# A change to a kernel

A Trainium2 kernel in raw Bass. Each change is traced through the code before it is run; then its result is given, and at the end why.

## The inputs

From the reference program:

~~~python
D_MODEL = 1024
BATCH = 1
SEQ = 1024
DEPTH = 1
DEC_BATCH = 1
DEC_SEQ = 256
PAST_LEN = 128
D_MIX = D_MODEL
HEAD_DIM = 64
D_ATTN = D_MIX // 2
N_HEADS = D_ATTN // HEAD_DIM
N_KV_HEADS = 2
Q_PER_KV = N_HEADS // N_KV_HEADS
D_KV = N_KV_HEADS * HEAD_DIM
D_CONV = D_MIX - D_ATTN
CONV_WIDTH = 31
CONV_PAD = CONV_WIDTH // 2
D_IN = D_ATTN + 2 * D_KV + 2 * D_CONV
N_EXPERTS = 16
CAPACITY_FACTOR = 2
D_EXPERT = D_MODEL
GRID_W = 64
ROPE_THETA = 10000.0
ROPE_AXIS_DIM = HEAD_DIM // 2
Q_BLOCK = 128
EPS = 1e-6
kernel_name = "hybrid_conformer_axialgqa_ec_moe_encoder"
_drawn_inputs = setup_inputs
def setup_inputs(seed: int = 0) -> dict:
    key = jax.random.key(seed)
    ks = jax.random.split(key, 24)
    f32 = jnp.float32
    nrm = lambda k, shape, sc: jax.random.normal(k, shape, f32) * sc
    D = D_MODEL
    return {
        "x_prompt": nrm(ks[0], (BATCH, SEQ, D), 1.0),
        "x_sample": nrm(ks[1], (DEC_BATCH, DEC_SEQ, D), 1.0),
        "c_prompt": nrm(ks[2], (BATCH, D), 1.0),
        "c_sample": nrm(ks[3], (DEC_BATCH, D), 1.0),
        "ada_w": nrm(ks[4], (DEPTH, D, 6 * D), 0.5 * D ** -0.5),
        "ada_b": nrm(ks[5], (DEPTH, 6 * D), 0.02),
        "norm_mix": 1.0 + nrm(ks[6], (DEPTH, D), 0.05),
        "w_in": nrm(ks[7], (DEPTH, D, D_IN), D ** -0.5),
        "q_norm": 1.0 + nrm(ks[8], (DEPTH, HEAD_DIM), 0.05),
        "k_norm": 1.0 + nrm(ks[9], (DEPTH, HEAD_DIM), 0.05),
        "conv_w": nrm(ks[10], (DEPTH, CONV_WIDTH, 1, D_CONV), CONV_WIDTH ** -0.5),
        "conv_b": nrm(ks[11], (DEPTH, D_CONV), 0.02),
        "conv_ln_g": 1.0 + nrm(ks[12], (DEPTH, D_CONV), 0.05),
        "conv_ln_b": nrm(ks[13], (DEPTH, D_CONV), 0.02),
        "w_out": nrm(ks[14], (DEPTH, D_MIX, D), D_MIX ** -0.5),
        "norm_ffn": 1.0 + nrm(ks[15], (DEPTH, D), 0.05),
        "w_router": nrm(ks[16], (DEPTH, D, N_EXPERTS), D ** -0.5),
        "w_gate": nrm(ks[17], (DEPTH, N_EXPERTS, D, D_EXPERT), D ** -0.5),
        "w_up": nrm(ks[18], (DEPTH, N_EXPERTS, D, D_EXPERT), D ** -0.5),
        "w_down": nrm(ks[19], (DEPTH, N_EXPERTS, D_EXPERT, D), D_EXPERT ** -0.5),
    }
def setup_inputs(seed=0):
    import zlib
    import numpy as np
    out = dict(_drawn_inputs(seed))
    spreads = {}
    factors = {'ada_b': 3.94,
     'norm_mix': 6.786,
     'q_norm': 8.0,
     'k_norm': 8.0,
     'conv_b': 8.0,
     'conv_ln_g': 7.046,
     'conv_ln_b': 8.0,
     'norm_ffn': 5.212}
    for name, (base, spread) in spreads.items():
        noise = np.random.default_rng([zlib.crc32(name.encode()), seed]).standard_normal(out[name].shape)
        drawn = base * np.exp(spread * noise) if base else spread * noise
        out[name] = __import__('jax').numpy.asarray(drawn.astype(out[name].dtype))
    for name, factor in factors.items():
        out[name] = (out[name] * factor).astype(out[name].dtype)
    return out
~~~

## The kernel

This version passes the check below. Parts that the changes do not touch are left out, as marked.

~~~python
from contextlib import ExitStack
import numpy as np
import concourse.bass as bass
from concourse import mybir
F32 = mybir.dt.float32
F32R = mybir.dt.float32r
U32 = mybir.dt.uint32
ACT = mybir.ActivationFunctionType
ALU = mybir.AluOpType
AX = mybir.AxisListType
P = 128
D = 1024
KC = D // P
SP_TOK, SS_TOK = 1024, 256
TOK = SP_TOK + SS_TOK
NT = TOK // P
NPAIR = NT // 2
# ... lines 18 to 20 left out
QPK = NH // NKV
# ... lines 22 to 24 left out
CC = DC // P
TAPS = 31
# ... lines 27 to 29 left out
NE = 16
CAP_P = 2 * SP_TOK // NE
CAP_S = 2 * SS_TOK // NE
CAP = CAP_P + CAP_S
EPS = 1e-6
LOWEST = -1.0
# ... lines 36 to 43 left out
SHIFT1, SCALE1, GATE1, SHIFT2, SCALE2, GATE2 = (i * KC for i in range(6))
ADA_BLOCK = 512
STRIP = 32
ADA_SETS = ((SHIFT1, 4), (GATE1, 4), (SCALE2, 4))
ROW_C, ROW_NMIX, ROW_NFFN, ROW_CB, ROW_LG, ROW_LB, ROW_AB = 0, 16, 24, 32, 36, 40, 44
ROWS = ROW_AB + 48
def encoder_layer(nc, x_p, x_s, c_p, c_s, ada_w, ada_b, norm_mix, w_in, q_norm, k_norm, conv_w, conv_b,
                  ln_g, ln_b, w_out, norm_ffn, w_router, w_gate, w_up, w_down, rope_cos, rope_sin,
                  y_p, y_s):
    xn_p = nc.dram_tensor("xn_prompt", (SP_TOK, D), F32).ap()
    xn_s = nc.dram_tensor("xn_sample", (SS_TOK, D), F32).ap()
    base = 16512
    small = base
    Z1 = small + 16384
    Z2 = Z1 + 81920
    Z3 = Z2 + 93184
    at = {"small": small}
    def put(name, shape, dt, offset):
        return nc.alloc_sbuf_tensor_at(name, shape, dt, offset=offset)
    def keep(name, shape, dt=F32):
        n = int(np.prod(shape[1:])) * 4
        t = put(name, shape, dt, at["small"])
        at["small"] += (n + 31) // 32 * 32
        assert at["small"] <= Z1
        return t
    ident = keep("ident", [P, P])
    ones = keep("ones", [P, P])
    cols = keep("cols", [P, ROWS])
    taps = keep("taps", [P, CC, TAPS])
    silu_pad = keep("silu_pad", [P, KC, STRIP])
# ... lines 74 to 82 stand in the diff
    negmax = keep("negmax", [P, 4])
    pick = keep("pick", [P, NE])
    eps_col = keep("eps_col", [P, 1])
    g_top_p = keep("g_top_p", [P, NE])
    g_top_s = keep("g_top_s", [P, NE])
    i_top_p = keep("i_top_p", [P, NE], U32)
    i_top_s = keep("i_top_s", [P, NE], U32)
    i_row_s = keep("i_row_s", [P, NE], U32)
    i_now = keep("i_now", [P, 4], U32)
# ... lines 92 to 136 left out
    x1 = put("x1", [P, 2, D], F32, Z1 + 40960)
    xn2 = put("xn2", [P, 2, D], F32, Z1 + 49152)
    h2_t = put("h2_t", [P, KC, 2 * P], F32, Z2 + 65536)
    w_hi = put("w_hi", [P, KC, D], F32R, Z2)
    w_lo = put("w_lo", [P, KC, D], F32R, Z1)
    s_hi = put("s_hi", [P, 2, KC, P], F32R, Z2 + 73728)
    mix_lo = put("mix_lo", [P, CC, TOK], F32R, Z1 + 57344)
    c_lo = [put(f"c_lo{i}", [P, CC, n], F32R, c_at[i]) for i, (_, n) in enumerate(SPANS)]
    logits_t = put("logits_t", [P, TOK], F32, Z2 + 81920)
    assert NE <= STRIP
    router = silu_pad
    HALF = SP_TOK // 2
# ... lines 149 to 167 stand in the diff
    raw = [put(f"raw{i}", [P, KC, D], F32, o) for i, o in enumerate((Z1, Z2, Z2 + 32768))]
    low = [put(f"low{i}", [P, KC, D], F32R, o) for i, o in enumerate((Z1, Z2, Z2 + 32768))]
    high_at = [Z1 + 57344 + 4096 * i for i in range(5)] + [Z1 + 32768 + 4096 * i for i in range(6)] + [Z1 + 77824]
    high = [put(f"high{i}", [P, D], F32R, o) for i, o in enumerate(high_at)]
    assert len(high) == RING
    xg_p = put("xg_p", [CAP_P, D], F32, Z3)
    xg_s = put("xg_s", [CAP_S, D], F32, Z3 + 4096)
# ... lines 175 to 177 left out
    gate2_p = put("gate2_p", [P, D], F32, Z3 + 16384)
# ... lines 179 to 187 left out
    gate2_s = put("gate2_s", [P, D // 4], F32, at["small"])
    bias_rows = put("bias_rows", [8, D // 4], F32, at["small"] + 8192)
    assert at["small"] + 8192 + D <= Z1
    with ExitStack() as ctx:
        two = [ctx.enter_context(nc.psum_tensor(f"banks{2 * i}", [P, 2, 512], F32)) for i in range(4)]
        def bank(k):
            return two[k // 2][:, k % 2, :]
        def sem(name):
            return ctx.enter_context(nc.semaphore(name))
        rows_loaded = sem("rows_loaded")
        gains_loaded = sem("gains_loaded")
        router_loaded = sem("router_loaded")
# ... lines 200 to 220 left out
        x_root = sem("x_root")
        x_recip = sem("x_recip")
# ... lines 223 to 268 left out
        mix_ready = sem("mix_ready")
        mix_gated = sem("mix_gated")
        x1_ready = sem("x1_ready")
        x1_squared = sem("x1_squared")
# ... lines 273 to 278 stand in the diff
        t2_free = [sem(f"t2_free{i}") for i in range(2)]
# ... lines 280 to 286 stand in the diff
        router_inv = sem("router_inv")
        aff_ready = sem("aff_ready")
# ... lines 289 to 295 stand in the diff
        top_copied = sem("top_copied")
        top_flipped = sem("top_flipped")
        idx_chosen = sem("idx_chosen")
        top_turned = sem("top_turned")
# ... lines 300 to 302 left out
        gathered_p = sem("gathered_p")
        gathered_s = sem("gathered_s")
# ... lines 305 to 327 left out
        gate2_made = sem("gate2_made")
        gate2_ready = sem("gate2_ready")
# ... lines 330 to 339 left out
        for p in range(1, NPAIR + 1):
            if p > 1:
                order(("q", p - 2, 0), 3)
                order(("q", p - 2, 1), 3)
            if p < NPAIR:
# ... lines 345 to 350 stand in the diff
            return (p + NPAIR - 1) % NPAIR
        def tile(q):
            return 2 * pair(q // 2) + q % 2
        def x_rows(p):
            src = x_s[0] if group(p) else x_p[0, 2 * P * p:2 * P * (p + 1), :]
            return src.rearrange("(a q) d -> q a d", q=P)
        def a_cols(p):
            return A_SAMPLE if group(p) else A_PROMPT + 2 * P * p
# ... lines 359 to 378 left out
        def _(sp):
# ... lines 380 to 426 left out
            sp.dma_start(w_out_sb[:, :, :], w_out[0].rearrange("(k q) n -> q k n", q=P)).then_inc(w_out_loaded, 16)
# ... lines 428 to 430 left out
            def load_gate_up(e, h, before=None):
                for i in range(KC // 2):
                    if before is not None:
                        sp.wait_ge(chunk_used, before + KC * h + 2 * i + 2)
                    pair = slice(2 * i, 2 * i + 2)
                    sp.dma_start(raw[h][:, pair, 0:D // 2], gate_view[e, h, :, pair, :]).then_inc(raw_loaded[2 * h + i // 2], 16)
                    sp.dma_start(raw[h][:, pair, D // 2:D], up_view[e, h, :, pair, :]).then_inc(raw_loaded[2 * h + i // 2], 16)
            def load_down(e, before=None):
                for i in range(KC // 2):
                    if before is not None:
                        sp.wait_ge(chunk_used, before + 2 * KC + 2 * i + 2)
                    pair = slice(2 * i, 2 * i + 2)
                    sp.dma_start(raw[2][:, pair, :], down_view[e, :, pair, :]).then_inc(raw_loaded[4 + i // 2], 16)
            for p in range(NPAIR):
                if p == 0:
                    sp.wait_ge(mixed, STEPS)
# ... lines 447 to 464 stand in the diff
                load_gate_up(e, 0, before)
                load_gate_up(e, 1, before)
                load_down(e, before)
        @block.gpsimd
        def _(pool):
            pool.memset(ident[:, :], 0.0).then_inc(ident_made, 1)
            pool.memset(ones[:, :], 1.0).then_inc(fills_made, 1)
            pool.memset(eps_col[:, :], EPS).then_inc(fills_made, 1)
# ... lines 473 to 477 left out
            pool.tensor_tensor(pick[:, :], ident[:, 0:NE], ident[:, STRIP:STRIP + NE], ALU.add).then_inc(pick_made, 1)
            for j in range(2, 4):
                pool.wait_ge(pick_made, j - 1)
                pool.tensor_tensor(pick[:, :], pick[:, :], ident[:, STRIP * j:STRIP * j + NE], ALU.add).then_inc(pick_made, 1)
            pool.memset(a_t[:, :, 0:A_PROMPT], 0.0).then_inc(fills_made, 1)
            pool.memset(a_t[:, :, A_PROMPT + SP_TOK:A_SAMPLE], 0.0).then_inc(fills_made, 1)
            pool.memset(a_t[:, :, A_SAMPLE + SS_TOK:A_ROW], 0.0).then_inc(fills_made, 1)
            pool.wait_ge(fills_made, 5)
            for j in range(4):
                if j:
                    pool.wait_ge(strip_no_made, j)
                pool.memset(strip_no[STRIP * j:STRIP * (j + 1), :], float(j)).then_inc(strip_no_made, 1)
# ... lines 490 to 494 left out
            for q in range(NT):
# ... lines 496 to 499 left out
                pool.tensor_tensor(sq[:, :, :], qk[a][:, :, :], qk[a][:, :, :], ALU.mult).then_inc(sq_ready, 1)
# ... lines 501 to 504 left out
                for b in range(2):
                    for g, h0, nh in ((0, 0, NH), (1, NH, NKV)):
                        t = tab[:, g:g + 1, :, b].to_broadcast([P, nh, HD // 2])
                        last = pool.tensor_tensor(out[:, h0:h0 + nh, :, b], even[:, h0:h0 + nh, :, 1 - b], t, ALU.mult)
# ... lines 509 to 520 stand in the diff
                pool.wait_ge(idx_copied, n)
                pool.sem_inc(pool_steps, 1)
                pool.indirect_dma_start(xg_s[:, :], None, xn_s, bass.IndirectOffsetOnAxis(i_now[0:CAP_S, 1:2], axis=0)).then_inc(gathered_s, 16)
                pool.indirect_dma_start(xg_p[:, :], None, xn_p, bass.IndirectOffsetOnAxis(i_now[:, 0:1], axis=0)).then_inc(gathered_p, 16)
            pool.wait_ge(fills_made, 5)
            for a in range(2):
                pool.wait_ge(xn_stored[a], 16 * NPAIR)
                pool.wait_ge(y_stored[a], 16 * NPAIR)
            pool.sem_inc(ye_free, 1)
            pool.wait_ge(top_ready, 3)
            pool.tensor_copy(i_now[0:CAP_S, 1:2], i_top_s[0:CAP_S, 0:1]).then_inc(idx_copied, 1)
            pool.wait_ge(idx_copied, 1)
            pool.indirect_dma_start(xg_s[:, :], None, xn_s, bass.IndirectOffsetOnAxis(i_now[0:CAP_S, 1:2], axis=0)).then_inc(gathered_s, 16)
# ... lines 534 to 536 left out
            pool.indirect_dma_start(xg_p[:, :], None, xn_p, bass.IndirectOffsetOnAxis(i_now[:, 0:1], axis=0)).then_inc(gathered_p, 16)
# ... lines 538 to 560 left out
        def _(act):
# ... lines 562 to 565 left out
            def copy_rows(s):
# ... lines 567 to 572 left out
                act.activation(mod_rows[0:r, :], bank(2)[0:r, :], ACT.Copy).then_inc(rows_copied, 1)
            def square_x(p):
                act.wait_ge(x_loaded, 16 * (p + 1))
                if p:
                    act.wait_ge(x_recip, p)
# ... lines 578 to 584 stand in the diff
                for c in range(2):
                    k = 2 * i + c
                    last = act.activation(h_t[:, (p + 1) % 2, k, :], bank(n % 2)[:, 256 * c:256 * (c + 1)], ACT.Identity,
                                          scale=a1[:, k, group(pair(p)):group(pair(p)) + 1],
                                          bias=mod[:, SHIFT1 + k, group(pair(p)):group(pair(p)) + 1])
# ... lines 590 to 663 left out
            def silu_span(s):
                for c in range(CC):
                    act.wait_ge(scaled, CC * s + c + 1)
                    act.activation(c_t[s][:, c, :], c_t[s][:, c, :], ACT.Silu, scale=cols[:, ROW_LG + c:ROW_LG + c + 1],
                                   bias=cols[:, ROW_LB + c:ROW_LB + c + 1]).then_inc(conv_out, 1)
# ... lines 669 to 682 left out
            def exponent(n, h, nk):
# ... lines 684 to 686 left out
                act.activation(probs[:, h % 2, 0:P * nk], two[h % 2][:, :, :].rearrange("p b n -> p (b n)")[:, 0:P * nk], ACT.Exp,
                               bias=negmax[:, h:h + 1], accum_out=sums[:, n // QPK % 2, h:h + 1]).then_inc(probs_ready, 1)
# ... lines 689 to 743 left out
            root(2)
            silu_span(2)
            def norm2(q):
                a = q % 2
# ... lines 748 to 771 stand in the diff
            tile_high(2)
# ... lines 773 to 796 stand in the diff
                act.wait_ge(chunk_used, STREAM * e + c + 1)
                act.activation(high[c % RING][:, :], raw[ph][:, k, :], ACT.Copy).then_inc(hi_ready, 1)
            def silu_strips(e, h):
                act.wait_ge(strips_done, STREAM * e + KC * (h + 1))
                act.activation(sil_s[2 * CAP_S:4 * CAP_S, h, :], bank(6)[0:2 * CAP_S, 256 * h:256 * h + 256], ACT.Silu).then_inc(sil_s_ready, 1)
# ... lines 802 to 804 left out
            def hid_high(e, h):
                act.wait_ge(hid_turned, 2 * e + h + 1)
                act.activation(hid_hi[:, 4 * h:4 * h + 4, :], bank(7).rearrange("p (k q) -> p k q", k=4), ACT.Copy).then_inc(hid_hi_ready, 1)
            def strips_hid(e):
                act.wait_ge(hs_turned, e + 1)
                act.activation(hs_t[:, :, :], bank(7)[:, 0:KC * CAP_S].rearrange("p (k q) -> p k q", k=KC), ACT.Copy).then_inc(hs_copied, 1)
            def strips_x(e):
                act.wait_ge(xs_turned, e + 1)
                for k in range(KC):
                    last = act.activation(xs_t[:, k, :], bank(7)[:, CAP_S * k:CAP_S * (k + 1)], ACT.Identity,
                                          scale=a2[:, k, 1:2], bias=mod[:, SHIFT2 + k, 1:2])
# ... lines 816 to 864 left out
        def _(pe):
# ... lines 866 to 989 left out
            def mod_row(out, row, bias_row, c, n):
                m = out.shape[0]
                pe.matmul(out, ident[:, row:row + 1].to_broadcast([P, m]), mod_rows[:, c:c + n], start=True, stop=False)
                for i in range(n // 256):
                    last = pe.matmul(out[:, 256 * i:256 * (i + 1)], ident[0:8, bias_row + i:bias_row + i + 1].to_broadcast([8, m]),
                                     bias_rows[:, :], start=False, stop=(i == n // 256 - 1))
                return last
            def gate_row(n):
                g, half = n // 2, n % 2
# ... lines 999 to 1027 left out
            def scores(n):
                j, t, t0, nk, _ = steps[n // QPK]
# ... lines 1030 to 1032 left out
                k0 = P * t0
# ... lines 1034 to 1048 left out
            def weigh(s, pair):
                j, t, t0, nk, _ = steps[s]
# ... lines 1051 to 1083 left out
                        weigh(s, 0)
            weigh(STEPS - 1, 1)
            turn_inv(STEPS - 1)
            mean(2)
# ... lines 1088 to 1108 stand in the diff
                        pe.wait_ge(t2_free[n % 2], n // 2)
# ... lines 1110 to 1125 stand in the diff
                pe.wait_ge(logits_copied, p + 1)
                for t in range(2 * p, 2 * p + 2):
                    i = 2 * (t % HT) + t // HT if t < 2 * HT else t
                    last = pe.matmul(bank(7)[:, NE * i:NE * (i + 1)], logits_t[:, P * t:P * (t + 1)], pick[:, :], start=True, stop=True)
                return last
            pe.wait_ge(w_lo_ready, KC)
# ... lines 1132 to 1186 stand in the diff
            pe.matmul(bank(4)[:, 0:2 * NE], flip[:, :], top_sb[:, :, LOW2:RANKED], start=True, stop=True).then_inc(top_flipped, 1)
            def chunk(e, c, s_hi_k, s_lo_k, b):
                ph, k = c // KC, c % KC
                w_high, w_low = high[c % RING], low[ph][:, k, :]
                pe.wait_ge(hi_ready, STREAM * e + c + 1)
                for h in range(2):
                    half = slice(512 * h, 512 * h + 512)
                    pe.matmul(bank(b + h), s_hi_k, w_high[:, half], start=(k == 0), stop=False)
                    pe.matmul(bank(b + h), s_lo_k, w_high[:, half], start=False, stop=False)
                pe.wait_ge(lo_ready, STREAM * e + c + 1)
                for h in range(2):
                    half = slice(512 * h, 512 * h + 512)
# ... lines 1199 to 1292 left out
        def _(dve):
# ... lines 1294 to 1296 left out
            def make_tables():
                dve.wait_ge(gains_loaded, 64)
                dve.tensor_scalar(gains[:, 0, :], gains[:, 0, :], HD ** -0.5, None, ALU.mult).then_inc(gains_scaled, 1)
                dve.wait_ge(gains_scaled, 1)
                dve.tensor_scalar(ngains[:, :, :], gains[:, :, :], -1.0, None, ALU.mult).then_inc(gains_scaled, 1)
                dve.wait_ge(gains_scaled, 2)
                for g in range(2):
# ... lines 1304 to 1307 left out
                    def over_tiles(v):
                        return v.unsqueeze(1).to_broadcast([P, 8, HD // 2])
                    for b in range(2):
                        dve.tensor_tensor(out_c[:, :, :, b], cos_sb[:, :, :], over_tiles(gain[:, :, b]), ALU.mult).then_inc(tables_ready, 1)
                    dve.tensor_tensor(out_s[:, :, :, 0], sin_sb[:, :, :], over_tiles(ngain[:, :, 1]), ALU.mult).then_inc(tables_ready, 1)
# ... lines 1313 to 1319 stand in the diff
            norm_x(0)
            dve.wait_ge(rows_turned, 1)
            dve.wait_ge(cols_ready, 2)
            def mod_cols(s, turned=7):
                c0, nb = ADA_SETS[s]
                for j in range(nb):
                    c = c0 + 4 * j
                    bias = cols[:, ROW_AB + c:ROW_AB + c + 4].unsqueeze(2).to_broadcast([P, 4, 2])
# ... lines 1328 to 1332 left out
            def scale_of(out, norm_row, scale_col):
                gain = cols[:, norm_row:norm_row + KC].unsqueeze(2).to_broadcast([P, KC, 2])
                dve.scalar_tensor_tensor(out=out[:, :, :], in0=mod[:, scale_col:scale_col + KC, :], scalar=1.0, in1=gain,
                                         op0=ALU.add, op1=ALU.mult).then_inc(scale_ready, 1)
# ... lines 1337 to 1462 left out
            AHEAD = 7
# ... lines 1464 to 1483 left out
            def tile_low(q):
                dve.wait_ge(s_hi_ready, q + 1)
                attn, conv = tile_parts(mix_t, c_t, q)
                attn_lo, conv_lo = tile_parts(mix_lo, c_lo, q)
                dve.tensor_tensor(attn_lo, attn, s_hi[:, q % 2, 0:CC, :].bitcast(F32), ALU.subtract)
                dve.tensor_tensor(conv_lo, conv, s_hi[:, q % 2, CC:KC, :].bitcast(F32), ALU.subtract).then_inc(s_lo_ready, 1)
# ... lines 1490 to 1503 left out
            LATE = CC * (TAPS - AHEAD)
# ... lines 1505 to 1530 left out
            tile_low(0)
            tile_low(1)
            def gate_mix(q):
                a = q % 2
# ... lines 1535 to 1584 stand in the diff
                dve.wait_ge(router_sum, g + 1)
# ... lines 1586 to 1634 stand in the diff
            dve.tensor_scalar(i_row_s[:, :], bank(0)[:, NE:2 * NE], 4.0, strip_no[:, 0:1], ALU.mult, ALU.add).then_inc(top_ready, 1)
            dve.tensor_copy(i_top_s[0:CAP_S, 0:NE], bank(0)[0:CAP_S, NE:2 * NE]).then_inc(top_ready, 1)
            dve.wait_ge(top_turned, 2)
            dve.tensor_copy(top_sb[:, :, :], bank(1)[:, 0:2 * RANKED].rearrange("p (i e) -> p i e", i=2)).then_inc(top_copied, 1)
# ... lines 1639 to 1642 left out
            dve.scalar_tensor_tensor(out=idx_step[:, :], in0=top_sb[:, 1, 0:NE], scalar=float(-HALF), in1=second[:, 1, :],
                                     op0=ALU.add, op1=ALU.subtract).then_inc(idx_chosen, 1)
            dve.tensor_tensor(g_top_p[:, 0:NE], top_sb[:, 0, 0:NE], second[:, 0, :], ALU.max).then_inc(top_ready, 1)
            dve.wait_ge(idx_chosen, 2)
            dve.tensor_tensor(idx_step[:, :], idx_step[:, :], from_low[:, :], ALU.mult).then_inc(idx_chosen, 1)
            dve.wait_ge(idx_chosen, 3)
            dve.scalar_tensor_tensor(out=i_top_p[:, 0:NE], in0=second[:, 1, :], scalar=float(HALF), in1=idx_step[:, :],
                                     op0=ALU.add, op1=ALU.add).then_inc(top_ready, 1)
# ... lines 1651 to 1672 left out
            def up_rows(e, h):
                dve.wait_ge(sil_ready, 2 * e + h + 1)
                half = slice(512 * h, 512 * h + 512)
# ... lines 1676 to 1686 left out
            def y_rows(e):
                dve.wait_ge(chunk_used, RING + STREAM * e + STREAM)
                for h in range(2):
                    half = slice(512 * h, 512 * h + 512)
# ... lines 1691 to 1750 left out
        args.append(nc.dram_tensor(name, a.shape, mybir.dt.from_np(a.dtype), kind="ExternalInput").ap())
    for name, shape in (("out_prompt", (1, SP_TOK, D)), ("out_sample", (1, SS_TOK, D))):
        args.append(nc.dram_tensor(name, shape, F32, kind="ExternalOutput").ap())
# ... lines 1754 to 1756 left out
~~~

## The check

Each version is built for the chip and then run in the instruction-level simulator with its race detector on. The run must end, and the outputs must be finite and agree with the reference within bounds. A version can fail by a data race, a semaphore race, a deadlock, NaN or inf, wrong values, a read of memory that it has not written, or a refusal by the build. The simulator fills memory that was never written with NaN and refuses most reads of bytes that still belong to an earlier tile. The race detector takes semaphore waits and drains, with what follows from them, as order. Queue order serves between TensorE's matmuls and transposes, except in the row-tile case below; on another engine it does not order a compute instruction's write after an earlier compute instruction's read, whatever the distance. It also counts as data races, when nothing orders them, two engines on one PSUM bank and 32-partition quadrant, reads included; two matmuls from different row tiles of one tiling mode into one bank and quadrant; and two Pool instructions in which different Q7 cores both read or both write the same 16 partitions, the cores being counted from each operand's start partition. A wait on an engine's compute instruction covers its earlier compute instructions. Most reads of SBUF or PSUM bytes last written under another tensor's name are refused, padding included.

## Change 1, to the kernel above

~~~diff
--- before.py
+++ after.py
@@ -74,9 +74,9 @@
     mod = keep("mod", [P, 6 * KC, 2])
     a1 = keep("a1", [P, KC, 2])
     a2 = keep("a2", [P, KC, 2])
-    ss_x = keep("ss_x", [P, 2])
-    rt_x = keep("rt_x", [P, 2])
-    rs_x = keep("rs_x", [P, 2])
+    ss_x = keep("ss_x", [P, NT])
+    rt_x = keep("rt_x", [P, NT])
+    rs_x = keep("rs_x", [P, NT])
     ss_q = keep("ss_q", [P, 2, 10])
     rt_q = keep("rt_q", [P, 2, 10])
     rs_q = keep("rs_q", [P, 2, 10])
@@ -149,19 +149,21 @@
     HT = HALF // P
     LOW2 = 32
     RANKED = LOW2 + NE
-    aff_h = put("aff_h", [P, HT, 3, NE], F32, Z2 + 87040)
-    aff_r = put("aff_r", [P, SS_TOK // P, NE], F32, Z2 + 87808)
-    aff_p = put("aff_p", [RANKED, HALF], F32, Z1 + 77824)
+    FILLED = 2 * LOW2
+    JOINT = FILLED + NE
+    JOINT_FROM = (CAP_P - CAP_S) // 8
+    aff_h = put("aff_h", [P, HT, 4, NE], F32, Z2 + 87040)
+    aff_r = put("aff_r", [P, SS_TOK // P, NE], F32, Z2 + 90112)
+    aff_p = put("aff_p", [JOINT, HALF], F32, Z1 + 77824)
+    router_p = put("router_p", [P, KC, STRIP], F32, Z2 + 88064)
+    router_b = put("router_b", [P, KC, 2, NE], F32, Z2 + 81920)
     flip = put("flip", [P, P], F32, Z3 + 20480)
     top_sb = put("top_sb", [P, 2, RANKED], F32, Z2 + 91648)
     from_low = put("from_low", [P, NE], F32, Z2 + 92032)
     idx_step = put("idx_step", [P, NE], F32, Z2 + 92096)
-    aff_s = put("aff_s", [NE, SS_TOK], F32, Z2 + 88064)
-    top_p = put("top_p", [RANKED, 2, CAP_P], F32, Z2 + 89088)
-    top_s = put("top_s", [NE, 1, CAP_S], F32, Z2 + 90112)
+    top_p = put("top_p", [JOINT, 2, CAP_P], F32, Z2 + 89088)
     top_s4 = put("top_s4", [NE, 2, 4, CAP_S], F32, Z2 + 92160)
-    idx_p = put("idx_p", [RANKED, CAP_P], U32, Z2 + 90624)
-    idx_s = put("idx_s", [NE, CAP_S], U32, Z2 + 91136)
+    idx_p = put("idx_p", [JOINT, CAP_P], U32, Z2 + 90624)
     NPH = 3
     STREAM = NPH * KC
     RING = STREAM // 2
@@ -273,6 +275,9 @@
         x1_root = sem("x1_root")
         x1_recip = sem("x1_recip")
         xn2_ready = sem("xn2_ready")
+        xn2_late = sem("xn2_late")
+        router_split = sem("router_split")
+        bias_made = sem("bias_made")
         y_stored = [sem(f"y_stored{a}") for a in range(2)]
         xn_stored = [sem(f"xn_stored{a}") for a in range(2)]
         t2_ready = [sem(f"t2_ready{i}") for i in range(2)]
@@ -280,7 +285,7 @@
         logits_ready = sem("logits_ready")
         logits_copied = sem("logits_copied")
         logits_turned = sem("logits_turned")
-        router_max = sem("router_max")
+        router_logits = sem("router_logits")
         router_shifted = sem("router_shifted")
         router_exp = sem("router_exp")
         router_sum = sem("router_sum")
@@ -289,7 +294,6 @@
         aff_turned = sem("aff_turned")
         aff_copied = sem("aff_copied")
         top_p_step = sem("top_p_step")
-        top_s_step = sem("top_s_step")
         flip_made = sem("flip_made")
         padding_made = sem("padding_made")
         top_float = sem("top_float")
@@ -345,6 +349,7 @@
                 order(("x", p), 4)
         order(("q", NPAIR - 1, 0), 3)
         order(("q", NPAIR - 1, 1), 3)
+        LATE = 2 * NPAIR - 3
         def group(p):
             return 1 if p == NPAIR - 1 else 0
         def pair(p):
@@ -447,18 +452,31 @@
                 else:
                     sp.wait_ge(x1_ready, 2 * p)
                 sp.dma_start(x_again[:, :, :], x_rows(p)).then_inc(x_reloaded, 16)
+                dst_y = y_s[0] if group(p) else y_p[0, 2 * P * p:2 * P * (p + 1)]
+                dst_n = xn_s if group(p) else xn_p[2 * P * p:2 * P * (p + 1)]
                 if p == NPAIR - 1:
                     sp.wait_ge(mix_ready, NT)
                     load_gate_up(0, 0)
+                    for a in range(2):
+                        sp.wait_ge(x1_ready, 2 * p + a + 1)
+                        sp.dma_start(dst_y[P * a:P * (a + 1), :], x1[:, a, :]).then_inc(y_stored[a], 16)
+                    sp.wait_ge(xn2_late, 2)
+                    sp.dma_start(dst_n[0:P, :], xn2[:, 0, :]).then_inc(xn_stored[0], 16)
+                    load_gate_up(0, 1)
+                    sp.wait_ge(xn2_late, 3)
+                    sp.dma_start(dst_n[P:2 * P, :], xn2[:, 1, :]).then_inc(xn_stored[1], 16)
+                    continue
                 for a in range(2):
                     q = 2 * p + a
-                    dst_y = y_s[0] if group(p) else y_p[0, 2 * P * p:2 * P * (p + 1)]
-                    dst_n = xn_s if group(p) else xn_p[2 * P * p:2 * P * (p + 1)]
                     sp.wait_ge(x1_ready, q + 1)
                     sp.dma_start(dst_y[P * a:P * (a + 1), :], x1[:, a, :]).then_inc(y_stored[a], 16)
-                    sp.wait_ge(xn2_ready, q + 1)
+                    if q < LATE:
+                        sp.wait_ge(xn2_ready, q + 1)
+                    else:
+                        sp.wait_ge(xn2_late, 1)
                     sp.dma_start(dst_n[P * a:P * (a + 1), :], xn2[:, a, :]).then_inc(xn_stored[a], 16)
-            load_gate_up(0, 1)
+            sp.wait_ge(gathered_s, 16)
+            sp.wait_ge(gathered_p, 16)
             load_down(0)
             with sp.Fori(1, NE) as e:
                 before = RING + STREAM * (e - 1)
@@ -509,12 +527,17 @@
                 last.then_inc(rot2_ready, 1)
             for span in range(len(SPANS)):
                 pool.wait_ge(conv_done[span], CC * TAPS)
-            pool.memset(aff_h[:, :, 1, :], 0.0).then_inc(padding_made, 1)
+            pool.memset(aff_h[:, :, 1:4:2, :], 0.0).then_inc(padding_made, 1)
             for q in range(NT):
                 p, a = q // 2, q % 2
                 pool.wait_ge(x_reloaded, 16 * (p + 1))
                 pool.wait_ge(mix_gated, q + 1)
                 pool.tensor_tensor(x1[:, a, :], x1[:, a, :], x_again[:, a, :], ALU.add).then_inc(x1_ready, 1)
+                if q == 0:
+                    pool.wait_ge(padding_made, 1)
+                    pool.wait_ge(x1_ready, 1)
+                    pool.memset(aff_p[FILLED:JOINT, SS_TOK:HALF], LOWEST).then_inc(padding_made, 1)
+                    pool.wait_ge(padding_made, 2)
             def fetch(e, n):
                 pool.tensor_copy(i_now[:, 0:1], i_top_p[:, bass.ds(e, 1)]).then_inc(idx_copied, 1)
                 pool.tensor_copy(i_now[0:CAP_S, 1:2], i_top_s[0:CAP_S, bass.ds(e, 1)]).then_inc(idx_copied, 1)
@@ -578,7 +601,7 @@
                 for a in range(2):
                     act.activation(junk[:, (p + 1) % 2, a, :], x_in[:, a, :], ACT.Square, accum_out=ss_x[:, a:a + 1]).then_inc(x_squared, 1)
                 act.wait_ge(x_squared, 2 * p + 2)
-                act.activation(rt_x[:, :], ss_x[:, :], ACT.Sqrt, scale=1.0 / D, bias=eps_col[:, :]).then_inc(x_root, 1)
+                act.activation(rt_x[:, 0:2], ss_x[:, 0:2], ACT.Sqrt, scale=1.0 / D, bias=eps_col[:, :]).then_inc(x_root, 1)
             def x_out(p, i):
                 n = turn_at["x", p] + i
                 act.wait_ge(t_ready[n % 2], n // 2 + 1)
@@ -748,24 +771,20 @@
                 act.wait_ge(x1_ready, q + 1)
                 if q >= 2:
                     act.wait_ge(xn_stored[a], 16 * (q // 2))
-                    act.wait_ge(t2_ready[1], 2 * ((q - 2) // 2) + 2)
-                if q:
-                    act.wait_ge(x1_recip, q)
-                act.activation(xn2[:, a, :], x1[:, a, :], ACT.Square, accum_out=ss_x[:, 0:1]).then_inc(x1_squared, 1)
+                act.activation(xn2[:, a, :], x1[:, a, :], ACT.Square, accum_out=ss_x[:, q:q + 1]).then_inc(x1_squared, 1)
                 act.wait_ge(x1_squared, q + 1)
-                act.activation(rt_x[:, 0:1], ss_x[:, 0:1], ACT.Sqrt, scale=1.0 / D, bias=eps_col[:, :]).then_inc(x1_root, 1)
+                act.activation(rt_x[:, q:q + 1], ss_x[:, q:q + 1], ACT.Sqrt, scale=1.0 / D, bias=eps_col[:, :]).then_inc(x1_root, 1)
+            def xn_out(q):
+                act.wait_ge(x1_recip, q + 1)
+                act.activation(xn2[:, q % 2, :], x1[:, q % 2, :], ACT.Copy, scale=rs_x[:, q:q + 1]).then_inc(xn2_late, 1)
             def h2_out(p):
                 if p:
                     act.wait_ge(logits_ready, p)
                 for i in range(0, 4, 1 if p == NPAIR - 1 else 2):
                     n = 4 * p + i
                     act.wait_ge(t2_ready[n % 2], n // 2 + 1)
-                    for c in range(2):
-                        k = 2 * i + c
-                        last = act.activation(h2_t[:, k, :], bank(4 + n % 2)[:, 256 * c:256 * (c + 1)], ACT.Identity,
-                                              scale=a2[:, k, group(p):group(p) + 1],
-                                              bias=mod[:, SHIFT2 + k, group(p):group(p) + 1])
-                    last.then_inc(t2_free[n % 2], 1)
+                    act.activation(h2_t[:, 2 * i:2 * i + 2, :], bank(4 + n % 2).rearrange("p (c q) -> p c q", c=2),
+                                   ACT.Copy).then_inc(t2_free[n % 2], 1)
             def logits_out(p):
                 act.wait_ge(logits_ready, p + 1)
                 act.activation(logits_t[:, 2 * P * p:2 * P * (p + 1)], bank(6)[:, 0:2 * P], ACT.Copy).then_inc(logits_copied, 1)
@@ -773,24 +792,31 @@
             for p in range(NPAIR - 1):
                 norm2(2 * p)
                 tile_high(2 * p + 3)
-                norm2(2 * p + 1)
-                h2_out(p)
                 if p < NPAIR - 2:
+                    norm2(2 * p + 1)
+                    h2_out(p)
                     tile_high(2 * p + 4)
+                else:
+                    h2_out(p)
+                    norm2(2 * p + 1)
                 logits_out(p)
             def exp_logits(g, v):
                 act.wait_ge(router_shifted, g + 1)
                 act.activation(v, v, ACT.Exp).then_inc(router_exp, 1)
             exp_logits(0, aff_h[:, :, 0:3:2, :])
+            xn_out(2 * NPAIR - 3)
             norm2(2 * NPAIR - 2)
+            for h in range(2):
+                act.wait_ge(gate2_made, h + 1)
+                act.activation(gate2_p[:, 512 * h:512 * h + 512], bank(h), ACT.Copy).then_inc(gate2_ready, 1)
+            xn_out(2 * NPAIR - 2)
+            h2_out(NPAIR - 1)
             norm2(2 * NPAIR - 1)
-            act.wait_ge(gate2_made, 1)
-            act.activation(gate2_p[:, 0:512], bank(0), ACT.Copy).then_inc(gate2_ready, 1)
-            act.activation(gate2_p[:, 512:D], bank(6), ACT.Copy).then_inc(gate2_ready, 1)
-            act.activation(gate2_s[:, :], bank(1)[:, 0:D // 4], ACT.Copy).then_inc(gate2_ready, 1)
-            h2_out(NPAIR - 1)
             logits_out(NPAIR - 1)
             exp_logits(1, aff_r[:, :, :])
+            xn_out(2 * NPAIR - 1)
+            act.wait_ge(gate2_made, 3)
+            act.activation(gate2_s[:, :], bank(3)[:, 0:D // 4], ACT.Copy).then_inc(gate2_ready, 1)
             def split_high(e, c):
                 ph, k = c // KC, c % KC
                 act.wait_ge(raw_loaded[c // 4], (32 if ph == 2 else 64) * (e + 1))
@@ -1088,21 +1114,21 @@
             spread_inv(STEPS - 1)
             variance(2)
             pe.wait_ge(probs_ready, HEADS_ALL)
-            def project_out(q, half):
+            def project_out(q, half, k0=0, k1=KC):
                 if q >= 2:
                     pe.wait_ge(mix_gated, q - 1)
                 attn, conv = tile_parts(mix_lo, c_lo, q)
                 pe.wait_ge(s_lo_ready, q + 1)
-                for k in range(KC):
+                for k in range(k0, k1):
                     high = s_hi[:, q % 2, k, :]
                     low = attn[:, k, :] if k < CC else conv[:, k - CC, :]
                     for i, (s, w) in enumerate(((high, w_hi), (high, w_lo), (low, w_hi))):
                         last = pe.matmul(two[q % 2][:, half, :], s, w[:, k, 512 * half:512 * half + 512],
                                          start=(k == 0 and i == 0), stop=(k == KC - 1 and i == 2))
-                if half == 1:
+                if half == 1 and k1 == KC:
                     last.then_inc(mix_ready, 1)
             def turn_x1(p):
-                pe.wait_ge(xn2_ready, 2 * p + 2)
+                pe.wait_ge(x1_ready, 2 * p + 2)
                 for i in range(4):
                     n = 4 * p + i
                     if n >= 2:
@@ -1110,16 +1136,17 @@
                     for c in range(2):
                         for a in range(2):
                             last = pe.transpose(bank(4 + n % 2)[:, 256 * c + P * a:256 * c + P * (a + 1)],
-                                                xn2[:, a, P * (2 * i + c):P * (2 * i + c + 1)], ident[:, :])
+                                                x1[:, a, P * (2 * i + c):P * (2 * i + c + 1)], ident[:, :])
                     last.then_inc(t2_ready[n % 2], 1)
             def route(p):
                 for b in range(2):
                     pe.wait_ge(t2_free[b], 2 * p + 2)
                 if p:
                     pe.wait_ge(logits_copied, p)
+                scaled_router = router if group(p) else router_p
                 for k in range(KC):
                     j = k % 4
-                    last = pe.matmul(bank(6)[STRIP * j:STRIP * (j + 1), 0:2 * P], router[:, k, :], h2_t[:, k, :],
+                    last = pe.matmul(bank(6)[STRIP * j:STRIP * (j + 1), 0:2 * P], scaled_router[:, k, :], h2_t[:, k, :],
                                      start=(k < 4), stop=(k >= KC - 4))
                 last.then_inc(logits_ready, 1)
             def turn_logits(p):
@@ -1132,55 +1159,65 @@
             pe.wait_ge(mixed, STEPS)
             pe.wait_ge(router_loaded, 16)
             pe.wait_ge(pick_made, 3)
+            def make_bias():
+                pe.wait_ge(router_split, 4)
+                for k in range(KC):
+                    last = pe.matmul(bank(7)[:, NE * NT:NE * (NT + 2)], ones[:, :], router_b[:, k, :, :].rearrange("p g e -> p (g e)"),
+                                     start=(k == 0), stop=(k == KC - 1))
+                last.then_inc(bias_made, 1)
             for p in range(NPAIR - 1):
                 project_out(2 * p, 0)
-                project_out(2 * p, 1)
                 if p:
                     pe.wait_ge(root_ready, 3)
                     turn_x1(p - 1)
-                if p >= 2:
-                    turn_logits(p - 2)
-                project_out(2 * p + 1, 0)
-                project_out(2 * p + 1, 1)
+                project_out(2 * p, 1)
+                if p == 1:
+                    make_bias()
                 if p:
                     route(p - 1)
-            project_out(2 * NPAIR - 2, 0)
+                project_out(2 * p + 1, 0)
+                if p:
+                    turn_logits(p - 1)
+                project_out(2 * p + 1, 1)
+            project_out(2 * NPAIR - 2, 0, 0, 6)
             turn_x1(NPAIR - 2)
-            turn_logits(NPAIR - 3)
+            project_out(2 * NPAIR - 2, 0, 6, KC)
             route(NPAIR - 2)
+            project_out(2 * NPAIR - 2, 1, 0, 2)
             turn_logits(NPAIR - 2).then_inc(logits_turned, 1)
+            project_out(2 * NPAIR - 2, 1, 2, KC)
             pe.wait_ge(aff_ready, 1)
             pe.wait_ge(padding_made, 1)
             for i in range(HT):
-                last = pe.transpose(bank(4)[0:RANKED, P * i:P * (i + 1)], aff_h[:, i, :, :].rearrange("p h e -> p (h e)"), ident[:, :])
+                last = pe.transpose(bank(6)[0:FILLED, P * i:P * (i + 1)], aff_h[:, i, :, :].rearrange("p h e -> p (h e)"), ident[:, :])
             last.then_inc(aff_turned, 1)
-            project_out(2 * NPAIR - 2, 1)
             project_out(2 * NPAIR - 1, 0)
             project_out(2 * NPAIR - 1, 1)
             pe.sem_inc(chunk_used, RING)
             pe.wait_ge(mix_gated, NT - 1)
             for h in range(2):
-                mod_row(bank((0, 6)[h]), STRIP * (2 + h), 4 + 2 * h, 0, 512)
-            for j in range(4):
-                last = mod_row(bank(1)[STRIP * j:STRIP * (j + 1), 0:256], STRIP * (2 + j // 2) + 1, 4 + j, 256 * (j % 2), 256)
-            last.then_inc(gate2_made, 1)
+                mod_row(bank(h), STRIP * (2 + h), 4 + 2 * h, 0, 512).then_inc(gate2_made, 1)
+            turn_x1(NPAIR - 1)
             pe.wait_ge(aff_copied, 1)
-            turn_x1(NPAIR - 1)
-            pe.wait_ge(gate2_ready, 3)
             route(NPAIR - 1)
             turn_logits(NPAIR - 1).then_inc(logits_turned, 1)
+            pe.wait_ge(mix_gated, NT)
+            for j in range(4):
+                last = mod_row(bank(3)[STRIP * j:STRIP * (j + 1), 0:256], STRIP * (2 + j // 2) + 1, 4 + j, 256 * (j % 2), 256)
+            last.then_inc(gate2_made, 1)
             pe.wait_ge(aff_ready, 2)
             for t in range(SP_TOK // P, NT):
                 o = 256 + P * (t - SP_TOK // P)
                 last = pe.transpose(bank(7)[0:NE, o:o + P], aff_r[:, t - SP_TOK // P, :], ident[:, :])
             last.then_inc(aff_turned, 1)
+            pe.wait_ge(gate2_ready, 3)
             pe.wait_ge(top_float, 2)
             for i in range(2):
                 last = pe.transpose(bank(0)[:, NE * i:NE * (i + 1)], top_s4[:, i, :, :].rearrange("e j q -> e (j q)"), ident[0:NE, 0:NE])
             last.then_inc(top_turned, 1)
             pe.wait_ge(top_float, 4)
             for i in range(2):
-                last = pe.transpose(bank(1)[:, RANKED * i:RANKED * (i + 1)], top_p[:, i, :], ident[0:RANKED, 0:RANKED])
+                last = pe.transpose(bank(1)[:, RANKED * i:RANKED * (i + 1)], top_p[0:RANKED, i, :], ident[0:RANKED, 0:RANKED])
             last.then_inc(top_turned, 1)
             pe.wait_ge(top_copied, 1)
             pe.wait_ge(flip_made, 2)
@@ -1313,7 +1350,7 @@
                     dve.tensor_tensor(out_s[:, :, :, 1], sin_sb[:, :, :], over_tiles(gain[:, :, 0]), ALU.mult).then_inc(tables_ready, 1)
             def norm_x(p):
                 dve.wait_ge(x_root, p + 1)
-                dve.reciprocal(rs_x[:, :], rt_x[:, :]).then_inc(x_recip, 1)
+                dve.reciprocal(rs_x[:, 0:2], rt_x[:, 0:2]).then_inc(x_recip, 1)
                 dve.wait_ge(x_recip, p + 1)
                 for a in range(2):
                     dve.tensor_scalar(x_in[:, a, :], x_in[:, a, :], rs_x[:, a:a + 1], None, ALU.mult).then_inc(x_normed, 1)
@@ -1535,50 +1572,66 @@
                 dve.wait_ge(mix_ready, q + 1)
                 if q >= 2:
                     dve.wait_ge(y_stored[a], 16 * (q // 2))
-                    dve.wait_ge(xn2_ready, q - 1)
+                    dve.wait_ge(t2_ready[1], 2 * ((q - 2) // 2) + 2)
+                    if q - 2 < LATE:
+                        dve.wait_ge(xn2_ready, q - 1)
+                    else:
+                        dve.wait_ge(xn2_late, 1)
                 g = group(q // 2)
                 dve.tensor_tensor(x1[:, a, :], two[a][:, :, :].rearrange("p b n -> p (b n)"), gate1_row[:, g, :], ALU.mult).then_inc(mix_gated, 1)
+            def recip_x1(q):
+                dve.wait_ge(x1_root, q + 1)
+                dve.reciprocal(rs_x[:, q:q + 1], rt_x[:, q:q + 1]).then_inc(x1_recip, 1)
             def norm_x1(q):
-                a = q % 2
-                dve.wait_ge(x1_root, q + 1)
-                dve.reciprocal(rs_x[:, 0:1], rt_x[:, 0:1]).then_inc(x1_recip, 1)
+                recip_x1(q)
                 dve.wait_ge(x1_recip, q + 1)
-                dve.tensor_scalar(xn2[:, a, :], x1[:, a, :], rs_x[:, 0:1], None, ALU.mult).then_inc(xn2_ready, 1)
+                dve.tensor_scalar(xn2[:, q % 2, :], x1[:, q % 2, :], rs_x[:, q:q + 1], None, ALU.mult).then_inc(xn2_ready, 1)
+            def split_router():
+                dve.wait_ge(router_loaded, 16)
+                for g in range(2):
+                    shift = mod[:, SHIFT2:SHIFT2 + KC, g:g + 1]
+                    dve.tensor_tensor(router_b[:, :, g, :], router[:, :, 0:NE], shift.to_broadcast([P, KC, NE]), ALU.mult).then_inc(router_split, 1)
+                dve.tensor_tensor(router_p[:, :, :], router[:, :, :], a2[:, :, 0:1].to_broadcast([P, KC, STRIP]), ALU.mult).then_inc(router_split, 1)
+                dve.wait_ge(router_split, 3)
+                dve.tensor_tensor(router[:, :, :], router[:, :, :], a2[:, :, 1:2].to_broadcast([P, KC, STRIP]), ALU.mult).then_inc(router_split, 1)
             def h2_out(p):
-                g = group(p)
                 if p:
                     dve.wait_ge(logits_ready, p)
                 for i in range(1, 4, 2):
                     n = 4 * p + i
                     dve.wait_ge(t2_ready[n % 2], n // 2 + 1)
-                    for c in range(2):
-                        k = 2 * i + c
-                        last = dve.tensor_scalar(h2_t[:, k, :], bank(4 + n % 2)[:, 256 * c:256 * (c + 1)], a2[:, k, g:g + 1],
-                                                 mod[:, SHIFT2 + k, g:g + 1], ALU.mult, ALU.add)
-                    last.then_inc(t2_free[n % 2], 1)
+                    dve.tensor_copy(h2_t[:, 2 * i:2 * i + 2, :], bank(4 + n % 2).rearrange("p (c q) -> p c q", c=2)).then_inc(t2_free[n % 2], 1)
             scale_span(2)
             dve.wait_ge(gate_rows_copied, 4)
             dve.wait_ge(scale_ready, 2)
             gate_mix(0)
             tile_low(2)
+            split_router()
             norm_x1(0)
-            gate_mix(1)
-            tile_low(3)
-            norm_x1(1)
-            for p in range(1, NPAIR - 1):
-                gate_mix(2 * p)
-                h2_out(p - 1)
-                tile_low(2 * p + 2)
-                norm_x1(2 * p)
+            for p in range(NPAIR - 1):
                 gate_mix(2 * p + 1)
                 tile_low(2 * p + 3)
-                norm_x1(2 * p + 1)
-            h2_out(NPAIR - 2)
-            def shift_logits(g, lg, v, m):
+                h2_out(p)
+                if p < NPAIR - 2:
+                    norm_x1(2 * p + 1)
+                    gate_mix(2 * p + 2)
+                    tile_low(2 * p + 4)
+                    norm_x1(2 * p + 2)
+            recip_x1(2 * NPAIR - 3)
+            def shift_logits(g, lg, v, m, rs):
+                bias = bank(7)[:, NE * (NT + g):NE * (NT + g + 1)]
+                for _ in v.shape[1:-1]:
+                    bias = bias.unsqueeze(1)
                 dve.wait_ge(logits_turned, g + 1)
-                dve.tensor_reduce(m, lg, AX.X, ALU.max).then_inc(router_max, 1)
-                dve.wait_ge(router_max, g + 1)
-                dve.tensor_tensor(v, lg, m.unsqueeze(len(m.shape)).to_broadcast(list(v.shape)), ALU.subtract).then_inc(router_shifted, 1)
+                dve.wait_ge(x1_recip, (2 * NPAIR - 2, 2 * NPAIR)[g])
+                dve.tensor_tensor(v, lg, rs.unsqueeze(len(rs.shape)).to_broadcast(list(v.shape)), ALU.mult).then_inc(router_logits, 1)
+                dve.wait_ge(bias_made, 1)
+                dve.wait_ge(router_logits, 3 * g + 1)
+                dve.tensor_tensor(v, v, bias.to_broadcast(list(v.shape)), ALU.add).then_inc(router_logits, 1)
+                dve.wait_ge(router_logits, 3 * g + 2)
+                dve.tensor_reduce(m, v, AX.X, ALU.max).then_inc(router_logits, 1)
+                dve.wait_ge(router_logits, 3 * g + 3)
+                dve.tensor_tensor(v, v, m.unsqueeze(len(m.shape)).to_broadcast(list(v.shape)), ALU.subtract).then_inc(router_shifted, 1)
             def affinities(g, v, m, inv):
                 dve.wait_ge(router_exp, g + 1)
                 dve.tensor_reduce(m, v, AX.X, ALU.add).then_inc(router_sum, 1)
@@ -1586,49 +1639,53 @@
                 dve.reciprocal(inv, m).then_inc(router_inv, 1)
                 dve.wait_ge(router_inv, g + 1)
                 dve.tensor_tensor(v, v, inv.unsqueeze(len(inv.shape)).to_broadcast(list(v.shape)), ALU.mult).then_inc(aff_ready, 1)
-            def top_eight(vals, top, idx, r, rounds, step):
+            def top_eight(r):
+                n = JOINT if r >= JOINT_FROM else RANKED
+                eight = top_p[0:n, 0, 8 * r:8 * r + 8]
                 if r:
-                    dve.wait_ge(step, 3 * r)
-                dve.max(top[:, 0, 8 * r:8 * r + 8], vals[:, :]).then_inc(step, 1)
-                dve.wait_ge(step, 3 * r + 1)
-                dve.max_index(idx[:, 8 * r:8 * r + 8], top[:, 0, 8 * r:8 * r + 8], vals[:, :]).then_inc(step, 1)
-                if r < rounds - 1:
-                    dve.wait_ge(step, 3 * r + 2)
-                    dve.match_replace(vals[:, :], top[:, 0, 8 * r:8 * r + 8], vals[:, :], LOWEST).then_inc(step, 1)
+                    dve.wait_ge(top_p_step, 3 * r)
+                dve.max(eight, aff_p[0:n, :]).then_inc(top_p_step, 1)
+                dve.wait_ge(top_p_step, 3 * r + 1)
+                dve.max_index(idx_p[0:n, 8 * r:8 * r + 8], eight, aff_p[0:n, :]).then_inc(top_p_step, 1)
+                if r < CAP_P // 8 - 1:
+                    dve.wait_ge(top_p_step, 3 * r + 2)
+                    dve.match_replace(aff_p[0:n, :], eight, aff_p[0:n, :], LOWEST).then_inc(top_p_step, 1)
             TP = SP_TOK // P
             prompt_rows = [smx[:, i, 0:TP].rearrange("p (s h) -> p s h", h=2) for i in range(3)]
             sample_rows = [smx[:, i, TP:NT] for i in range(3)]
             prompt_aff, sample_aff = aff_h[:, :, 0:3:2, :], aff_r[:, :, :]
-            shift_logits(0, bank(7)[:, 0:NE * TP].rearrange("p (s h e) -> p s h e", h=2, e=NE), prompt_aff, prompt_rows[0])
+            shift_logits(0, bank(7)[:, 0:NE * TP].rearrange("p (s h e) -> p s h e", h=2, e=NE), prompt_aff, prompt_rows[0],
+                         rs_x[:, 0:TP].rearrange("p (h s) -> p s h", h=2))
             affinities(0, prompt_aff, prompt_rows[1], prompt_rows[2])
             dve.wait_ge(aff_turned, 1)
-            dve.tensor_copy(aff_p[:, :], bank(4)[0:RANKED, :]).then_inc(aff_copied, 1)
+            dve.tensor_copy(aff_p[0:FILLED, :], bank(6)[0:FILLED, :]).then_inc(aff_copied, 1)
             dve.wait_ge(aff_copied, 1)
             for r in range(CAP_P // 8):
-                top_eight(aff_p, top_p, idx_p, r, CAP_P // 8, top_p_step)
-                if r == 3:
+                if r == JOINT_FROM:
+                    dve.wait_ge(padding_made, 2)
+                    dve.wait_ge(aff_copied, 2)
+                top_eight(r)
+                if r == 0:
                     gate_mix(2 * NPAIR - 2)
+                if r == 4:
+                    recip_x1(2 * NPAIR - 2)
                 if r == 5:
-                    norm_x1(2 * NPAIR - 2)
-                if r == 6:
                     gate_mix(2 * NPAIR - 1)
-                if r == 8:
-                    norm_x1(2 * NPAIR - 1)
-                if r == 12:
-                    shift_logits(1, bank(7)[:, NE * TP:NE * NT].rearrange("p (t e) -> p t e", e=NE), sample_aff, sample_rows[0])
-                if r == 13:
+                if r == 9:
+                    recip_x1(2 * NPAIR - 1)
+                    shift_logits(1, bank(7)[:, NE * TP:NE * NT].rearrange("p (t e) -> p t e", e=NE), sample_aff, sample_rows[0],
+                                 rs_x[:, TP:NT])
+                if r == 10:
                     affinities(1, sample_aff, sample_rows[1], sample_rows[2])
-                if r == 14:
+                if r == 11:
                     dve.wait_ge(aff_turned, 2)
-                    dve.tensor_copy(aff_s[:, :], bank(7)[0:NE, 256:256 + SS_TOK]).then_inc(aff_copied, 1)
-                    dve.wait_ge(aff_copied, 2)
-                    for i in range(CAP_S // 8):
-                        top_eight(aff_s, top_s, idx_s, i, CAP_S // 8, top_s_step)
-                    dve.wait_ge(top_s_step, 3 * (CAP_S // 8) - 1)
-                    dve.tensor_copy(top_s4[:, 0, :, :], top_s[:, 0:1, :].to_broadcast([NE, 4, CAP_S])).then_inc(top_float, 1)
-                    dve.tensor_copy(top_s4[:, 1, :, :], idx_s[:, :].unsqueeze(1).to_broadcast([NE, 4, CAP_S])).then_inc(top_float, 1)
+                    dve.tensor_copy(aff_p[FILLED:JOINT, 0:SS_TOK], bank(7)[0:NE, 256:256 + SS_TOK]).then_inc(aff_copied, 1)
             dve.wait_ge(top_p_step, 3 * (CAP_P // 8) - 1)
-            dve.tensor_copy(top_p[:, 1, :], idx_p[:, :]).then_inc(top_float, 2)
+            top_s = top_p[FILLED:JOINT, 0, CAP_P - CAP_S:CAP_P]
+            idx_s = idx_p[FILLED:JOINT, CAP_P - CAP_S:CAP_P]
+            dve.tensor_copy(top_s4[:, 0, :, :], top_s.unsqueeze(1).to_broadcast([NE, 4, CAP_S])).then_inc(top_float, 1)
+            dve.tensor_copy(top_s4[:, 1, :, :], idx_s.unsqueeze(1).to_broadcast([NE, 4, CAP_S])).then_inc(top_float, 1)
+            dve.tensor_copy(top_p[0:RANKED, 1, :], idx_p[0:RANKED, :]).then_inc(top_float, 2)
             dve.wait_ge(top_turned, 1)
             dve.tensor_copy(g_top_s[:, 0:NE], bank(0)[:, 0:NE]).then_inc(top_ready, 1)
             dve.wait_ge(strip_no_made, 4)
~~~

### Trace

1. Hunks in order.
 - `ss_x/rt_x/rs_x` widen from 2 to NT columns.
 - `aff_h` becomes `[P,4,4,16]`, `aff_r` moves, `aff_p/top_p/idx_p` get JOINT rows, `aff_s/top_s/idx_s` tensors go, `router_p` and `router_b` are new.
 - Semaphores `xn2_late`, `router_split`, `bias_made` and `router_logits` are added; `router_max` and `top_s_step` go.
 - SP: the last pair's stores are reordered, and `load_down(0)` waits for the gathers.
 - Pool: wider `aff_h` padding and a memset of `aff_p` rows 64:80.
 - ACT: per-tile statistics, `xn_out`, plain h2 copies, gate2 from banks 0, 1, 3.
 - PE: split `project_out`, transposes of `x1`, `make_bias` in bank 7, affinities in bank 6.
 - DVE: `split_router`, scale and bias after routing, joint top-k.

2. Constants: NPAIR=5, NT=10, LATE=7, CAP_P=128, CAP_S=32, FILLED=64, JOINT=80, JOINT_FROM=12. Space from Z2: `logits_t` 81920–87040, `aff_h` 87040–88064, `router_p` 88064–89088, `top_p` 89088–90112, `aff_r` 90112–90240, `idx_p` 90624–91136, `top_sb` 91648–92032, `top_s4` 92160–93184. Only `router_b` (81920–82944) overlaps, under `logits_t`. Small grows by 3·32=96 bytes; its total cannot be formed, since lines 92–136 are left out.

3. Does `logits_t` overwrite `router_b` too soon? On PE, `make_bias()` precedes `route(0)` at p=1. `logits_out(0)` waits `logits_ready` 1, whose increment covers the earlier matmuls. `turn_logits(p)` reads only columns that `logits_out(p)` wrote, so the name is right. Former owners of these bytes lie in left-out lines.

4. `split_router`: increments 1 and 2 (`router_b`), 3 (`router_p`), then `wait_ge(router_split, 3)` before the in-place write. That wait orders the earlier reads of `router`. PE waits 4. `scale_ready` 2 precedes it, so `a2` and `mod` stand. `router` is `silu_pad` under one name, and the strip padding was already read by the old matmul; `pick` weights it by zero.

5. Algebra: h2 = x1·rs·a2 + shift, so logits = rs·(x1·(a2·router)) + Σ shift·router. `router_p` uses group 0 and `router` group 1; route picks by `group(p)`. Bias columns 160:192 of bank 7 avoid logits 0:160 and transposes 256:512. Tile t goes to i=2(t%4)+t//4, and `rs_x` is viewed `(h s) -> s h`, t=4h+s: they agree. The bias gets two unsqueezes for `[P,4,2,16]` and one for `[P,2,16]`. Each pattern has three free dims, and each DVE instruction has at most one PSUM tensor input, the limit the Trainium skill's PSUM page sets.

6. Has a later start flag destroyed the bias? `make_bias` is an unbroken group of eight. `turn_logits` starts clear bits and leave data, as the same page says. DVE reads the data only.

7. x1 reuse: `gate_mix(q)` waits `t2_ready[1]` ≥ 2((q-2)//2)+2. For q=2 that is 2, and n=3 is the last transpose of pair 0; for q=9 it is 8, after n=15. Reads by `norm_x1` are covered by `xn2_ready`, q=9 by `xn2_late` 1, which is `xn_out(7)`. Stores are covered by `y_stored`.

8. xn2 reuse: `norm2(9)` waits `xn_stored[1]` 64, with stores of q=1,3,5,7. SP stores q=7 after `xn2_late` 1. `norm_x1` runs for q=0..6, giving `xn2_ready` 7, which SP at q=6 and `gate_mix(8)` need.

9. Deadlock, first trips. PE: project(2,0), `turn_x1(0)` needing x1_ready 2. DVE has done `gate_mix(1)` and `tile_low(3)`, then serves `h2_out(0)`; ACT has done `norm2(1)` before its share. `make_bias` needs `router_split` 4, which precedes `norm_x1(0)`. `turn_logits(0)` needs `logits_out(0)`, which follows `tile_high(4)`, fed by project(2,1), already issued. Middle trip p=2 repeats this, with tile_low(5) ahead of project(5).

10. Deadlock, last trip. `project_out(8,0,0,6)` needs mix_gated 7 and s_lo_ready 9, given by tile_low(8) at DVE p=2. `turn_x1(3)` needs gate_mix(7). `turn_logits(3)` needs ACT's h2_out(3), norm2(7), logits_out(3): all free. project(8,1) finishes before PE waits `aff_ready` 1, so `gate_mix(8)` at r=0 proceeds. mod_row at mix_gated 9, ACT copies, recip(8) at r=4, gate_mix(9) at r=5, turn_x1(4), ACT h2_out(4), norm2(9), route(4), logits_out(4), turn_logits(4). At r=9 DVE needs x1_root 10 and logits_turned 2: both reachable. `xn_out(9)` needs x1_recip 10, given. SP's x_again load for p=4 waits only on `xn2_late` 1, independent of tile 8. The gathers do not need `load_down`.

11. Banks. Bank 6 takes the transposes after logits_copied 4, DVE copies it, and PE waits `aff_copied` 1 before route(4). That same wait protects bank 7 from group 0's reads. Banks 0/1 for gate2 follow mix_gated 9; bank 3 follows mix_gated 10. Bank 0 is reused after `gate2_ready` 3. `make_bias` enters bank 7 earlier than logits did; `router_split` covers DVE, and DVE's `gate_rows_copied` and PE's `root_ready` waits cover ACT, as far as printed.

12. Joint top-k. `aff_p` rows 0:64 come from bank 6, with `aff_h` slots 1 and 3 zero through `1:4:2`. Rows 64:80 come from the pool memset (columns 256:512) and the DVE copy (0:256). At r=12 both are awaited. Rounds 0..11 use n=48, 12..15 use n=80, yielding 32 sample values at columns 96:128. Step count is 15·3+2=47, the wait used. Sample positions stay 0..255 since padding is LOWEST. Moving rows 64:80 to 0:16 is a single-input copy.

13. Pool: the memset starts at partition 64, where core counting differs from x1's add. `wait_ge(padding_made, 1)`, `wait_ge(x1_ready, 1)` and `wait_ge(padding_made, 2)` separate it on both sides.

14. `router_logits` counts 1,2,3 then 4,5,6, and `t2_free[1]` passes from DVE to ACT only after PE's wait of 8. Statistic columns are distinct, so the dropped `x1_recip` wait guards nothing now.

15. `ACT.Copy` with a column scale: the ScalarE page gives func(scale·in+bias), so the value is x1·rs; bias stays immediate.

16. Does `high[8]` (Z1+45056, x1[1]) overwrite what `xn_out(9)` reads? Both are on ACT, with no printed self-wait after `xn_out(9)`. The first `split_high` calls and their waits on the stores are left out; a wait on `xn_stored[1]` 80 would cover it, because SP waits `xn2_late` 3 first, and `high[10]` over xn2[1] needs exactly such a wait. The earlier x1[0] read is covered by `x1_squared` 10. Likewise `gate2_p` (Z3+16384) is now written before gate_mix(9), and its earlier occupant is not printed.

17. Weighing: no printed line shows a fault. The riskiest new access is the joint read of `aff_p` rows 64:80, closed by `padding_made` 2 and `aff_copied` 2. The remaining doubt is a race on `high[8]` or `gate2_p` through unseen lines. The forecast is a pass.

Verdict before the run: it passes the check (chance of passing: 76 in 100).

### Result

The version deadlocked.

~~~text
DeadlockException: Deadlock detected!
simulate(): machine quiescent with 22 timeline(s) still parked — deadlock:
  core 0 I-1928: parked on SemWait { wait: SyncWait { sync_type: semaphore, id: 194, ant_name: Some("t2_ready0"), wait_mode: sem_ge_imm, wait_value: Some(9), wait_reg: None }, receive_overhead_ns: 8 }
  core 0 I-320: parked on SemWait { wait: SyncWait { sync_type: semaphore, id: 182, ant_name: Some("x1_ready"), wait_mode: sem_ge_imm, wait_value: Some(10), wait_reg: None }, receive_overhead_ns: 0 }
  core 0 I-5848: parked on SemWait { wait: SyncWait { sync_type: semaphore, id: 182, ant_name: Some("x1_ready"), wait_mode: sem_ge_imm, wait_value: Some(10), wait_reg: None }, receive_overhead_ns: 12 }
  core 0 I-587: parked on SemWait { wait: SyncWait { sync_type: semaphore, id: 181, ant_name: Some("mix_gated"), wait_mode: sem_ge_imm, wait_value: Some(10), wait_reg: None }, receive_overhead_ns: 35 }
  core 0 I-8238: parked on SemWait { wait: SyncWait { sync_type: semaphore, id: 186, ant_name: Some("xn2_ready"), wait_mode: sem_ge_imm, wait_value: Some(8), wait_reg: None }, receive_overhead_ns: 7 }
[cut]
~~~

## Trying a fix

The one wait on `xn2_ready` for 8 is Vector's in `gate_mix(9)`. The change sets `LATE = 2 * NPAIR - 3`, which is 7, in the enclosing function, but the Vector block assigns its own `LATE = CC * (TAPS - AHEAD)`, which is 4·24 = 96. `gate_mix` sees that one, so `q - 2 < LATE` holds for 7, and it awaits a count that `norm_x1(0)` to `norm_x1(6)` leave at 7.

Without this multiply `mix_gated` stays at 9, so Pool's add waits for 10; SP's store and `turn_x1(4)` wait for `x1_ready` 10, and ACT's `h2_out(4)` for `t2_ready0` 9. The rest of the message is cut.

The repair must give `gate_mix` the value 7. A separate name does so without touching the convolution's constant; SP's test takes it too.

~~~diff
--- before.py
+++ after.py
@@ -350,5 +350,5 @@
         order(("q", NPAIR - 1, 0), 3)
         order(("q", NPAIR - 1, 1), 3)
-        LATE = 2 * NPAIR - 3
+        FIRST_LATE = 2 * NPAIR - 3
         def group(p):
             return 1 if p == NPAIR - 1 else 0
@@ -471,5 +471,5 @@
                     sp.wait_ge(x1_ready, q + 1)
                     sp.dma_start(dst_y[P * a:P * (a + 1), :], x1[:, a, :]).then_inc(y_stored[a], 16)
-                    if q < LATE:
+                    if q < FIRST_LATE:
                         sp.wait_ge(xn2_ready, q + 1)
                     else:
@@ -1574,5 +1574,5 @@
                     dve.wait_ge(y_stored[a], 16 * (q // 2))
                     dve.wait_ge(t2_ready[1], 2 * ((q - 2) // 2) + 2)
-                    if q - 2 < LATE:
+                    if q - 2 < FIRST_LATE:
                         dve.wait_ge(xn2_ready, q - 1)
                     else:
~~~

For q = 9 the test becomes 7 < 7, so `gate_mix` awaits `xn2_late` 1, which `xn_out(7)` gives without needing tile 9. The chain through `mix_gated` 10, `x1_ready` 10 and `t2_ready0` 9 then runs. No count or space changes. What the deadlock may have hidden is a race at `high[8]` over `x1`, which `xn_out(9)` reads; it rests on left-out lines. A pass is likely. Chance of passing: 77 in 100.

The patched version passed the check.

The pass confirms the cause: the renamed constant brings the test in `gate_mix(9)` to 7 < 7, and the run ends with outputs inside the bounds; the patched version was not run on a chip. It cures the fault, adds no order beyond what the change intended, and gives up neither an overlap nor a part of the change. The forecast's races at `high[8]` and `gate2_p` were doubts about left-out lines, and the detector reported neither.

## Why change 1 failed

The rule is Python's scoping, from the code: a name assigned in a function hides the same name outside it, also for functions nested inside. `gate_mix` is nested in the Vector function, so it takes that function's `LATE`; SP's test, as far as printed, takes the outer one.

No printed line of the kernel before the change binds an outer `LATE`, its wait on `xn2_ready` in `gate_mix` did not depend on that name, and its `norm_x1` ran for every tile. A chip would hang too: the Trainium skill's page on debugging hangs names unsatisfiable semaphore waits as a cause.

The trace in hindsight. Step 2 set "LATE=7" for the whole kernel, and step 7 used it inside the DVE function: "q=9 by `xn2_late` 1". Step 10 rested on this when it ran `gate_mix(9)` and called the waits at r=9 "both reachable". It was assumed that the new name had one binding. Searching the listing for the new name would have shown the second, in the DVE body before `def gate_mix`.

Step 8 had already counted seven `xn2_ready` increments; set against a wait for 8, that gives the deadlock. Step 10 is also incomplete on SP: the `x_again` load for p=4 has its own `x1_ready` 8 wait besides the `xn2_late` 1 queued before it; that wait can be met. Step 5's "Each pattern has three free dims" holds for the prompt's patterns only; the sample's have two, which has no part in the deadlock. Step 17's "no printed line shows a fault" is false. The doubts of step 16 on `high[8]` and `gate2_p` are in code that the repair leaves alone, and the patched version passed the simulator.

To carry over. When a change adds a Python name in an enclosing scope and nested engine functions read it, search each of those functions for another assignment of that name. Then evaluate each conditional wait with the value bound there and compare it with the total of increments.
